# A change to a kernel

A Trainium2 kernel in Tile. Each change is traced through the code before it is run; then its result is given, and at the end why.

## The reference

~~~python
import jax, jax.numpy as jnp
from jax import lax
import numpy as np
D_MODEL = 1024
BATCH = 1
SEQ = 1024
DEPTH = 1
EPS = 1e-6
POOL_WINDOWS = (2, 4, 8, 16)
N_POOL_GROUPS = len(POOL_WINDOWS)
POOL_WIDTH = D_MODEL // 2
POOL_GC = POOL_WIDTH // N_POOL_GROUPS
HEAD_DIM = 64
N_Q_HEADS = (D_MODEL // 2) // HEAD_DIM
N_KV_HEADS = 2
GROUP = N_Q_HEADS // N_KV_HEADS
ATTN_WIDTH = N_Q_HEADS * HEAD_DIM
KV_WIDTH = N_KV_HEADS * HEAD_DIM
WINDOW = 128
BLOCK = 128
NEG_INF = -1e30
ROPE_THETA = 500000.0
ROT_DIM = HEAD_DIM // 4
N_BRANCHES = 2
GATE_WIDTH = N_BRANCHES * D_MODEL
IN_SPLITS = (POOL_WIDTH, POOL_WIDTH + ATTN_WIDTH, POOL_WIDTH + ATTN_WIDTH + KV_WIDTH,
             POOL_WIDTH + ATTN_WIDTH + 2 * KV_WIDTH)
IN_WIDTH = POOL_WIDTH + ATTN_WIDTH + 2 * KV_WIDTH + GATE_WIDTH
D_FF = 4 * D_MODEL
kernel_name = "hybrid_pool_swa_sink_gated_block"
def _rmsnorm(x, g):
    xf = x.astype(jnp.float32)
    r = lax.rsqrt(jnp.mean(xf * xf, axis=-1, keepdims=True) + EPS)
    return (xf * r * g.astype(jnp.float32)).astype(x.dtype)
def _partial_rotary(t, cos, sin):
    half = ROT_DIM // 2
    t1 = t[..., :half]
    t2 = t[..., half:ROT_DIM]
    c = cos[None, :, None, :].astype(t.dtype)
    s = sin[None, :, None, :].astype(t.dtype)
    return jnp.concatenate([t1 * c - t2 * s, t2 * c + t1 * s, t[..., ROT_DIM:]], axis=-1)
def _multiscale_pool(u, w_pool, pool_scale):
    B, S, _ = u.shape
    uf = u.astype(jnp.float32)
    cs = jnp.pad(jnp.cumsum(uf, axis=1), ((0, 0), (1, 0), (0, 0)))
    t = jnp.arange(S)
    pooled = []
    for gi, w in enumerate(POOL_WINDOWS):
        c = cs[..., gi * POOL_GC:(gi + 1) * POOL_GC]
        upper = c[:, 1:]
        lower = jnp.pad(c[:, :S + 1 - w], ((0, 0), (w - 1, 0), (0, 0)))
        count = jnp.minimum(t + 1, w).astype(jnp.float32)[None, :, None]
        pooled.append((upper - lower) / count)
    pooled = jnp.stack(pooled, axis=2)
    diff = (pooled - uf.reshape(B, S, N_POOL_GROUPS, POOL_GC)).astype(u.dtype)
    mixed = jnp.einsum('bsgc,gcd->bsgd', diff, w_pool)
    return mixed.reshape(B, S, POOL_WIDTH) * pool_scale
def _sliding_window_sink_attention(q, k, v, sinks):
    B, S = q.shape[0], q.shape[1]
    nb = S // BLOCK
    qb = q.reshape(B, nb, BLOCK, N_KV_HEADS, GROUP, HEAD_DIM)
    def with_prev(t):
        tb = t.reshape(B, nb, BLOCK, N_KV_HEADS, HEAD_DIM)
        prev = jnp.pad(tb[:, :-1], ((0, 0), (1, 0), (0, 0), (0, 0), (0, 0)))
        return jnp.concatenate([prev, tb], axis=2)
    kk = with_prev(k)
    vv = with_prev(v)
    scale = HEAD_DIM ** -0.5
    s = jnp.einsum('bnqhgd,bnkhd->bnhgqk', qb, kk).astype(jnp.float32) * scale
    qi = jnp.arange(BLOCK)[:, None]
    kj = jnp.arange(2 * BLOCK)[None, :]
    rel = qi + BLOCK - kj
    band = (rel >= 0) & (rel < WINDOW)
    has_prev = (jnp.arange(nb) > 0)[:, None, None] | (kj >= BLOCK)[None]
    valid = band[None] & has_prev
    s = jnp.where(valid[None, :, None, None], s, NEG_INF)
    sink = jnp.broadcast_to(sinks.astype(jnp.float32).reshape(1, 1, N_KV_HEADS, GROUP, 1, 1),
                            s.shape[:-1] + (1,))
    p = jax.nn.softmax(jnp.concatenate([s, sink], axis=-1), axis=-1)[..., :-1]
    o = jnp.einsum('bnhgqk,bnkhd->bnqhgd', p.astype(v.dtype), vv)
    return o.reshape(B, S, ATTN_WIDTH)
def setup_inputs(seed: int = 0) -> dict:
    key = jax.random.key(seed)
    ks = jax.random.split(key, 16)
    nrm = jax.random.normal
    f32 = jnp.float32
    def gain(k):
        return 1.0 + 0.1 * nrm(k, (DEPTH, D_MODEL), f32)
    return {
        "x": nrm(ks[0], (BATCH, SEQ, D_MODEL), f32),
        "g_mix_pre": gain(ks[1]),
        "w_in": nrm(ks[2], (DEPTH, D_MODEL, IN_WIDTH), f32) * D_MODEL ** -0.5,
        "b_in": 0.02 * nrm(ks[3], (DEPTH, IN_WIDTH), f32),
        "w_pool": nrm(ks[4], (DEPTH, N_POOL_GROUPS, POOL_GC, POOL_GC), f32) * POOL_GC ** -0.5,
        "pool_scale": 1.0 + 0.1 * nrm(ks[5], (DEPTH, POOL_WIDTH), f32),
        "attn_sinks": 0.5 * nrm(ks[6], (DEPTH, N_Q_HEADS), f32),
        "w_branch_pool": nrm(ks[7], (DEPTH, POOL_WIDTH, D_MODEL), f32) * POOL_WIDTH ** -0.5,
        "w_branch_attn": nrm(ks[8], (DEPTH, ATTN_WIDTH, D_MODEL), f32) * ATTN_WIDTH ** -0.5,
        "w_out": nrm(ks[9], (DEPTH, D_MODEL, D_MODEL), f32) * D_MODEL ** -0.5,
        "g_mix_post": gain(ks[10]),
        "g_mlp_pre": gain(ks[11]),
        "w_up": nrm(ks[12], (DEPTH, D_MODEL, D_FF), f32) * D_MODEL ** -0.5,
        "w_down": nrm(ks[13], (DEPTH, D_FF, D_MODEL), f32) * D_FF ** -0.5,
        "g_mlp_post": gain(ks[14]),
    }
def reference(x, g_mix_pre, w_in, b_in, w_pool, pool_scale, attn_sinks, w_branch_pool,
              w_branch_attn, w_out, g_mix_post, g_mlp_pre, w_up, w_down, g_mlp_post):
    B, S, _ = x.shape
    pos = jnp.arange(S, dtype=jnp.float32)
    inv_freq = ROPE_THETA ** (-jnp.arange(0, ROT_DIM, 2, dtype=jnp.float32) / ROT_DIM)
    ang = pos[:, None] * inv_freq[None, :]
    cos, sin = jnp.cos(ang), jnp.sin(ang)
    for l in range(DEPTH):
        h = _rmsnorm(x, g_mix_pre[l])
        proj = jnp.einsum('bsd,de->bse', h, w_in[l]) + b_in[l]
        u_pool, q, k, v, gates = jnp.split(proj, IN_SPLITS, axis=-1)
        y_pool = _multiscale_pool(u_pool, w_pool[l], pool_scale[l])
        q = _partial_rotary(q.reshape(B, S, N_Q_HEADS, HEAD_DIM), cos, sin)
        k = _partial_rotary(k.reshape(B, S, N_KV_HEADS, HEAD_DIM), cos, sin)
        v = v.reshape(B, S, N_KV_HEADS, HEAD_DIM)
        y_attn = _sliding_window_sink_attention(
            q.reshape(B, S, N_KV_HEADS, GROUP, HEAD_DIM), k, v, attn_sinks[l])
        g = jax.nn.sigmoid(gates.astype(jnp.float32)).astype(x.dtype)
        g_pool, g_attn = g[..., :D_MODEL], g[..., D_MODEL:]
        merged = (g_pool * jnp.einsum('bsc,cd->bsd', y_pool, w_branch_pool[l])
                  + g_attn * jnp.einsum('bsc,cd->bsd', y_attn, w_branch_attn[l]))
        mix = jnp.einsum('bsd,de->bse', merged, w_out[l])
        x = x + _rmsnorm(mix, g_mix_post[l])
        h2 = _rmsnorm(x, g_mlp_pre[l])
        ff = jnp.einsum('bsf,fd->bsd',
                        jnp.square(jax.nn.relu(jnp.einsum('bsd,df->bsf', h2, w_up[l]))), w_down[l])
        x = x + _rmsnorm(ff, g_mlp_post[l])
    return x
_drawn_inputs = setup_inputs
def setup_inputs(seed=0):
    import zlib
    import numpy as np
    out = dict(_drawn_inputs(seed))
    spreads = {}
    factors = {'b_in': 3.3, 'attn_sinks': 8.0}
    for name, (base, spread) in spreads.items():
        noise = np.random.default_rng([zlib.crc32(name.encode()), seed]).standard_normal(out[name].shape)
        drawn = base * np.exp(spread * noise) if base else spread * noise
        out[name] = __import__('jax').numpy.asarray(drawn.astype(out[name].dtype))
    for name, factor in factors.items():
        out[name] = (out[name] * factor).astype(out[name].dtype)
    return out
~~~

## The kernel

This version passes the check below. Parts that the changes do not touch are left out, as marked.

~~~python
import numpy as np
from contextlib import ExitStack
import concourse.bass as bass
import concourse.tile as tile
from concourse import mybir
from concourse._compat import with_exitstack
F32 = mybir.dt.float32
F32R = mybir.dt.float32r
AF = mybir.ActivationFunctionType
ALU = mybir.AluOpType
AX = mybir.AxisListType
P = 128
S = 1024
D = 1024
NT = S // P
NK = D // P
EPS = 1e-6
NEG = -1e30
WINDOWS = (2, 4, 8, 16)
NH = 8
HD = 64
ROT = 16
THETA = 500000.0
F = 4096
NF = F // P
HEAD_ORDER = (0, 4, 1, 5, 2, 6, 3, 7)
PASSES = ((0, 0), (0, 1), (1, 0))
C_ID = 0
C_MASK = C_ID + P
C_COS = C_MASK + 2 * P
C_SIN = C_COS + NT * 8
C_CNT = C_SIN + NT * 8
C_N = C_CNT + 16
V_G = 0
V_BU = V_G + 8
V_BG = V_BU + 4
V_PS = V_BG + 16
V_GM = V_PS + 4
V_N = V_GM + 8
@with_exitstack
def block_kernel(ctx: ExitStack, tc, xt, x, consts, vecs, sinks, b_qkv, g_post, g_mlp_post,
# ... lines 42 to 44 left out
    cp = ctx.enter_context(tc.tile_pool(name="cp", bufs=1))
    bcp = ctx.enter_context(tc.tile_pool(name="bcp", bufs=2))
    st = ctx.enter_context(tc.tile_pool(name="st", bufs=3))
    wp = ctx.enter_context(tc.tile_pool(name="wp", bufs=6))
    sp = ctx.enter_context(tc.tile_pool(name="sp", bufs=3))
    psa_pool = tc.tile_pool(name="psa", bufs=1, space=bass.MemoryType.PSUM)
# ... lines 51 to 56 left out
    def nm(s):
        cnt[0] += 1
        return f"{s}_{cnt[0]}"
    def stage(shape):
        return st.tile([P] + shape, F32, tag="st", name=nm("st"))
    def wslot(shape):
        return wp.tile([P] + shape, F32R, tag="wh", name=nm("wh"))
    yp_pool = tc.tile_pool(name="yy", bufs=4, side="right")
    yy = yp_pool.__enter__()
    ga_ = ctx.enter_context(tc.tile_pool(name="ga", bufs=6))
    ap_pool = tc.tile_pool(name="ap", bufs=1)
    ap_ = ap_pool.__enter__()
    def at(tag, bufs, shape, dt=F32):
        return ap_.tile([P] + shape, dt, tag=tag, name=nm(tag), bufs=bufs)
    def bank(tag, shape=None):
        return psum["pool"].tile([P] + (shape or [512]), F32, tag=tag, name=nm(tag), bufs=psum["bufs"][tag])
    def small(n=8, tag="sm"):
        return sp.tile([P, n], F32, tag=tag, name=nm(tag))
    def flat(t):
        return t.rearrange("p a b -> p (a b)")
    def f32(ap):
        return ap.bitcast(F32)
    def split(hi, lo, src, eng=dve, first=None):
        if first is None:
            act.copy(hi, src)
        else:
            first.tensor_copy(hi, src)
        eng.tensor_tensor(lo, src, f32(hi), ALU.subtract)
# ... lines 85 to 99 left out
    ROOT_D = D ** -0.5
# ... lines 101 to 119 left out
    cst = cp.tile([P, C_N], F32, name="cst")
    vec = cp.tile([P, V_N], F32, name="vec")
    ssq = cp.tile([P, NT], F32, name="ssq")
    ms1 = cp.tile([P, NT], F32, name="ms1")
    eps_y = cp.tile([P, NT], F32, name="eps_y")
    cp.tile([P, 40], F32, name="room")
    snk = cp.tile([P, NH], F32, name="snk")
    nsnk = cp.tile([P, NH], F32, name="nsnk")
    r1 = cp.tile([P, NT], F32, name="r1")
    eps = cp.tile([P, 1], F32, name="eps")
    dve.memset(eps, EPS)
    pad = sp.tile([P, 32], F32, name="pad", bufs=1)
# ... lines 132 to 140 left out
    def bcast(src, n):
        t = bcp.tile([P, 1024], F32, tag="bc", name=nm("bc"))
        nc.sync.dma_start(t[:, :n], src.unsqueeze(0).broadcast_to([P, n]))
        return t
    xpool = tc.tile_pool(name="xp", bufs=16, side="right", reuse_waits="tile")
# ... lines 146 to 148 left out
    zeros = xp.tile([P, 2, 512], F32R, tag="x", name="zeros")
    dve.memset(f32(zeros[:, 0, :]), 0.0)
    def mm_q(n, k, bq):
        for j, (xh, h) in enumerate(PASSES):
            pe.matmul(bq, xs_[k][n // 4][:, xh, n % 4 * P:(n % 4 + 1) * P], wq[k][:, h, :],
                      start=k == 0 and j == 0, stop=k == NK - 1 and j == 2)
    def bkv_of(n):
        return bkv[n // 2 * 2][:, n % 2, :] if n < 4 else bkv[n][:, 0, :]
    def mm_kv(n, k, joint=False):
        for j, (xh, h) in enumerate(PASSES):
            pe.matmul(bkv_of(n), xs_[k][n // 4][:, xh, n % 4 * P:(n % 4 + 1) * P],
                      wkv[k // 2][:, h, k % 2, :], start=k == 0 and j == 0 and not (joint and n % 2),
                      stop=k == NK - 1 and j == 2 and not (joint and n % 2 == 0))
# ... lines 162 to 167 left out
    def token_square(n):
        t = at("s8", 3, [D])
        nc.sync.dma_start(t, x[n])
        act.activation(t, t, AF.Square, accum_out=ssq[:, n:n + 1])
    def cast_x(t, xs, gk, c, o):
        d = slice(c.start - o, c.stop - o)
        act.activation(t[:, 0, d], xs[:, c], AF.Identity, scale=gk)
        dve.scalar_tensor_tensor(t[:, 1, d], xs[:, c], gk, f32(t[:, 0, d]), ALU.mult, ALU.subtract)
    QUARTER, FIRST, SECOND = slice(0, 128), slice(0, 512), slice(512, 1024)
    REST = slice(128, 512)
    owed_x = []
    for k in range(NK):
        xs = at("s4", 4, [S])
        ws = stage([768]) if k else ws_first
        if k == 0:
# ... lines 183 to 185 left out
            nc.sync.dma_start(ws[:, 512:], w_qkv[k][:, 512:])
        elif k == 1:
            nc.sync.dma_start(xs[:, FIRST], xt[k][:, FIRST])
            nc.sync.dma_start(ws, w_qkv[k])
# ... lines 190 to 192 left out
        if k < 2:
            owed_x.append((k, xs))
        elif k == 2:
            for k_, x_ in owed_x:
                nc.sync.dma_start(x_[:, SECOND], xt[k_][:, SECOND])
        halves_ = [xp.tile([P, 2, 512], F32R, tag="x", name=nm("x")) for _ in range(2)]
        gk = vec[:, V_G + k:V_G + k + 1]
        q = wslot([2, 512]) if k < 6 else ga_.tile([P, 2, 512], F32R, tag="ga", name=nm("wq"))
        if k % 2 == 0:
            wkv.append(ga_.tile([P, 2, 2, 256], F32R, tag="ga", name=nm("wkv")))
# ... lines 203 to 236 left out
    def pre_qkv(n):
        tf = yy.tile([P, 1024], F32, tag="y", name=nm("y")) if n in (2, 3) else at("qkv", 3, [1024])
# ... lines 239 to 247 left out
        b = sp.tile([P, 10, 2, 8], F32, tag="rb", name=nm("rb"), bufs=1)
# ... lines 249 to 254 left out
    def split_v(src, tag, bufs):
        t = at(tag, bufs, [2, 2, HD], F32R)
        split(t[:, :, 0, :], t[:, :, 1, :], src, pool, pool)
        return t.rearrange("p a l d -> p a (l d)")
# ... lines 259 to 283 left out
    SCALE = HD ** -0.5
    def wide(ap):
        return ap.unsqueeze(1).unsqueeze(1).broadcast_to([P, 2, 2, P])
# ... lines 287 to 304 left out
    def score_prev(n, g):
        s4, other = prev.pop((n, g))
        dve.copy_predicated(s4, wide(from_prev), other)
    def softmax_max(n):
        s8 = scores[n].rearrange("p a b k -> p (a b) k")
        nmx, es, den = (sp.tile([P, NH], F32, tag=t, name=nm(t)) for t in ("nmx", "es", "den"))
        dve.tensor_reduce(nmx, s8, AX.X, ALU.max)
        dve.scalar_tensor_tensor(nmx, nmx, -SCALE, nsnk, ALU.mult, ALU.min)
        dve.tensor_tensor(es, snk, nmx, ALU.add)
        soft[n] = s8, nmx, es, den
    def softmax_exp(n, heads):
        s8, nmx, es, den = soft[n]
        if heads[0] == 0:
            act.activation(es, es, AF.Exp)
        for h in heads:
            act.activation(s8[:, h], s8[:, h], AF.Exp, scale=SCALE, bias=nmx[:, h:h + 1], accum_out=den[:, h:h + 1])
    def softmax_scale(n):
        s8, nmx, es, den = soft.pop(n)
        dve.tensor_tensor(den, den, es, ALU.add)
        dve.reciprocal(den, den)
        dve.tensor_tensor(s8, s8, den.unsqueeze(2).broadcast_to([P, NH, P]), ALU.mult)
    probs = {}
    def attend_t(n):
        s8 = scores.pop(n)
        pt = [at("s4", 4, [NH, P], F32R) for _ in range(2)]
        for kv in range(2):
            b = bank("at", [4, P])
            for m in range(4):
                pe.transpose(b[:, m], s8[:, kv, m], ident)
            split(*(t[:, 4 * kv:4 * kv + 4] for t in pt), b)
        probs[n] = pt, None
    def attend_own(n):
        if n:
            pt = probs[n][0]
            pc = [at("s4", 4, [NH, P], F32R) for _ in range(2)]
            for t, s in zip(pc, pt):
                dve.tensor_tensor(t, f32(s), own_t.unsqueeze(1).broadcast_to([P, NH, P]), ALU.mult)
            probs[n] = pt, pc
    def attend_v(n):
        pt, pc = probs.pop(n)
        yt = yy.tile([P, 2, 4, P], F32, tag="y", name=nm("yt"))
# ... lines 346 to 357 left out
    rb = bcp.tile([P, 1024], F32, tag="bc", name="rb_all")
    def make_rb():
        nc.sync.dma_start(r_dram.rearrange("n p -> p n"), r1)
        nc.sync.dma_start(rb, r_dram.rearrange("n p -> (n p)").unsqueeze(0).broadcast_to([P, S]))
    def load_w(src, shape):
        ws = stage(shape)
        nc.sync.dma_start(ws, src)
        hi, lo = wslot(shape), wslot(shape)
        split(hi, lo, ws)
        return hi, lo
    def mm_fm(bs, whi, wlo, rhs, nk):
        for k in range(nk):
            for th in range(2):
                for hl in range(2):
                    pe.matmul(bs[th], whi[:, k, :], rhs(k, hl, th), start=k == 0 and hl == 0, stop=False)
            for th in range(2):
                pe.matmul(bs[th], wlo[:, k, :], rhs(k, 0, th), start=False, stop=k == nk - 1)
    def xr(k, hl, th):
        return xs_[k][th][:, hl, :]
    OPERAND = {1: "B11", 2: "B21", 3: "B22", 4: "T4", 5: "T1", 6: "T2", 7: "T3"}
    class Pairs:
        def __init__(self, src, big, result, close_first, close0, close1):
            self.src, self.big, self.result = src, big, result
            self.close_first, self.close0, self.close1 = close_first, close0, close1
            self.X = {n: [None] * 4 for n in OPERAND.values()}
            self.raw, self.w, self.sums, self.f0, self.b1 = {}, {}, {}, {}, {}
        def sum_tile(self, p):
            return ga_.tile([P, 2, 4, P], F32, tag="ga", name=nm("ws"))
        def load(self, f, t=None):
            t = stage([NK, P]) if t is None else t
            nc.sync.dma_start(t, self.src[f])
            self.raw[f] = t
        def operand(self, p, i):
            r0, r1_ = self.raw[2 * p], self.raw.get(2 * p + 1)
            if i in (5, 6, 3):
# ... lines 393 to 396 left out
                if i == 6:
                    dve.tensor_tensor(s2, src, r0[:, :4], ALU.subtract)
                    src = s2
                elif i == 3:
                    src = r0[:, 4:]
                    dve.tensor_tensor(src, src, s2, ALU.subtract)
            elif i == 7:
                src = r0[:, :4]
                dve.tensor_tensor(src, r0[:, :4], r1_[:, :4], ALU.subtract)
# ... lines 406 to 410 left out
        def prepare(self, p):
            self.load(2 * p)
            self.operand(p, 1)
            self.operand(p, 2)
        def mm(self, b, p, i, kts=range(4), after=False):
            w, xo = self.w[p, i], self.X[OPERAND[i]]
            for kt in kts:
                for j, (wh, xh) in enumerate(PASSES):
                    pe.matmul(b, w[:, wh, kt, :], xo[kt][:, xh, :], start=not after and kt == 0 and j == 0,
                              stop=kt == 3 and j == 2, skip_group_check=after)
        def m1(self, p, b, f=None):
            self.b1[p] = b
            self.mm(b, p, 1)
            self.f0[p] = self.result() if f is None else f
            act.copy(self.f0[p][:, 512:], b)
        def m2(self, p):
            b = self.b1.pop(p)
            self.mm(b, p, 2, after=True)
            self.close_first(self.f0[p][:, :512], b)
# ... lines 430 to 461 left out
    def flush(todo):
        while todo:
            todo.pop(0)()
    def ar(shape):
        return ga_.tile([P] + shape, F32R, tag="ga", name=nm("ar"))
    def load_u(gi):
        ws = stage([NK, P])
        nc.sync.dma_start(ws, w_u[gi])
        def parts():
            wu[gi] = wslot([NK, P]), wslot([NK, P])
            split(*wu[gi], ws)
        between[1].append(parts)
    def load_wb(gi):
        ws = stage([D])
        nc.sync.dma_start(ws, w_bp[gi])
        def parts():
            hi, lo = wb[gi] = wslot([D]), wslot([D])
            sc = vec[:, V_PS + gi:V_PS + gi + 1]
            act.activation(hi, ws, AF.Identity, scale=sc)
            dve.scalar_tensor_tensor(lo, ws, sc, f32(hi), ALU.mult, ALU.subtract)
        between[0].append(parts)
    def u_half(gi, th):
        if th == 0:
            ut[gi] = ga_.tile([P, S], F32, tag="ga", name=nm("u"))
# ... lines 486 to 502 left out
    def wb_half(gi, dj):
        if dj == 0:
            wt[gi] = ga_.tile([P, D], F32, tag="ga", name=nm("wt"))
# ... lines 506 to 511 left out
        def out():
            act.copy(t[:, sl], b)
            if dj == 1:
                nc.sync.dma_start(wbp_dram[:, :, gi, :].rearrange("m c n -> c m n"),
                                  t.rearrange("c (m n) -> c m n", n=P))
        between[dj].append(out)
    ut, wt, wpts, held = {}, {}, [], [False]
    def others():
# ... lines 520 to 540 left out
        wpt = bcp.tile([P, 2, 4, P], F32R, tag="bc", name="wpt")
# ... lines 542 to 552 left out
    def release():
        held[0] = False
        while len(held) > 1:
            flush(between[held.pop()])
    stream = others()
    owed = [0.0]
    def fill(t):
        owed[0] += t
        while owed[0] > 0:
            c = next(stream, None)
            if c is None:
                owed[0] = 0.0
                return
            owed[0] -= c
    def window_sums(step):
        for gi in (1, 0, 2, 3):
            if 1 << step < WINDOWS[gi]:
                src, dst = (sum_dram[gi][step - 1] if step else u_dram[gi]), sum_dram[gi][step]
                if step:
                    pool.dma_start(dst, src, max_dma_last_dim=4096)
                pool.dma_start(dst[:, 1 << step:], src[:, :S - (1 << step)], accum_op=ALU.add)
    def pool_in(gi, u, t):
        w, bias = WINDOWS[gi], vec[:, V_BU + gi:V_BU + gi + 1]
        act.activation(u, u, AF.Identity, bias=bias)
        edge = t[:, :w - 1]
        dve.scalar_tensor_tensor(edge, edge, float(w), cst[:, C_CNT:C_CNT + w - 1], ALU.mult, ALU.mult)
        act.activation(t, t, AF.Identity, bias=bias, scale=1.0 / w)
        dve.tensor_tensor(u, t, u, ALU.subtract)
    def y_place():
        return flat(yy.tile([P, 2, 512], F32, tag="y", name=nm("t")))
    def gate_first(f, b):
        dve.tensor_tensor(f, b, rb[:, :512], ALU.mult)
    def gate_close(m, f):
        act.activation(f, f, AF.Sigmoid, bias=vec[:, V_BG + m:V_BG + m + 1])
        nc.scalar.dma_start(z_dram[m], f)
    def gate_close0(m, f):
        dve.tensor_tensor(f[:, 512:], f[:, 512:], rb[:, 512:], ALU.mult)
        gate_close(m, f)
    def gate_close1(m, f):
        dve.tensor_tensor(f, f, rb, ALU.mult)
        gate_close(m, f)
    def gate_result():
        return flat(yy.tile([P, 2, 512], F32, tag="y", name=nm("z")))
    gt = Pairs(w_g, ar, gate_result, gate_first, gate_close0, gate_close1)
    raw_x = {}
    def load_x(kt, place):
        for k in (kt, 4 + kt):
            t = place()
            nc.sync.dma_start(t, xt[k])
            raw_x.setdefault(kt, []).append(t)
    def build_gate(kt, place):
        ab = raw_x.pop(kt)
        act.activation(ab[0], ab[0], AF.Identity, scale=vec[:, V_G + kt:V_G + kt + 1])
        gb = vec[:, V_G + 4 + kt:V_G + 5 + kt]
        a0, a1, b0, b1 = (t[:, th * 512:(th + 1) * 512] for t in ab for th in range(2))
        dve.tensor_tensor(a0, a1, a0, ALU.subtract)
        dve.scalar_tensor_tensor(a1, b1, gb, a1, ALU.mult, ALU.subtract)
        dve.scalar_tensor_tensor(b1, b1, gb, a0, ALU.mult, ALU.subtract)
        dve.scalar_tensor_tensor(b0, b0, gb, b1, ALU.mult, ALU.subtract)
        yield
        for name, src in (("T2", b1), ("T1", a0), ("T3", a1), ("T4", b0)):
            t = place()
            split(t[:, 0, :], t[:, 1, :], src)
            gt.X[name][kt] = t
        yield
    for kt in range(4):
        for n, (k, th) in (("B11", (kt, 0)), ("B21", (4 + kt, 0)), ("B22", (4 + kt, 1))):
            gt.X[n][kt] = xs_[k][th]
    LOW, HIGH = range(4), range(4, 8)
    with tc.manual_schedule(engines={mybir.EngineType.PE, mybir.EngineType.DVE, mybir.EngineType.Activation}):
        rsqrt(r1, ssq, NT)
        make_rb()
        act.activation(warm, r1[:, :1], AF.Exp)
        pre_qkv(0)
        pre_qkv(1)
        pre_qkv(2)
        fill(7.0)
        post_qkv(0)
        fill(2.8)
        score(0, 0)
        score_prev(0, 0)
        pre_qkv(3)
        fill(1.0)
        score(0, 1)
        score_prev(0, 1)
        fill(0.7)
        post_qkv(1)
        softmax_max(0)
        fill(1.4)
        softmax_exp(0, range(3))
        fill(1.8)
        score(1, 0)
        score_prev(1, 0)
        softmax_exp(0, range(3, 8))
        post_qkv(2)
        fill(0.7)
        score(1, 1)
        softmax_scale(0)
        score_prev(1, 1)
        softmax_max(1)
        fill(3.7)
        for n in range(NT):
            attend_t(n)
            if n == 0:
                softmax_exp(1, LOW)
            if n + 2 < NT:
                score(n + 2, 0)
            if n + 1 < NT:
                softmax_exp(n + 1, HIGH)
            if n + 2 < NT:
                score_prev(n + 2, 0)
            attend_own(n)
            if n + 1 < NT:
                softmax_scale(n + 1)
            flush(late)
            held[0] = n == 4
            fill(3.6)
            if n + 2 < NT:
                score(n + 2, 1)
                score_prev(n + 2, 1)
                softmax_max(n + 2)
            if n + 3 < NT:
                post_qkv(n + 3)
            release()
            if n + 2 < NT:
                softmax_exp(n + 2, LOW)
            if n == 6:
                load_x(0, lambda: at("qkv", 3, [S]))
            elif n == 7:
                gt.prepare(0)
            held[0] = True
            fill(3.0 if n == NT - 1 else 4.2)
            attend_v(n)
            release()
        gt.prepare(1)
        fill(1e3)
        flush(between[0])
        flush(between[1])
        gt.prepare(2)
        load_x(1, lambda: ga_.tile([P, S], F32, tag="ga", name=nm("xr")))
        for _ in build_gate(0, lambda: xp.tile([P, 2, 512], F32R, tag="x", name=nm("T"))):
            pass
    ap_pool.__exit__(None, None, None)
    psa_pool.__exit__(None, None, None)
    psum["pool"] = ctx.enter_context(tc.tile_pool(name="ps", bufs=4, space=bass.MemoryType.PSUM,
                                                reuse_waits="tile"))
    psum["bufs"] = {"at": 4, "mm": 4}
    gp_pool = tc.tile_pool(name="gp", bufs=17, reuse_waits="tile")
    gp = gp_pool.__enter__()
    def g32(shape):
        return gp.tile([P] + shape, F32, tag="g", name=nm("g"))
    def gr(shape):
        return gp.tile([P] + shape, F32R, tag="g", name=nm("gr"))
    def negate(names, kh, th):
        t = bcp.tile([P, 2, 512], F32, tag="bc", name=nm("neg"))
        nc.sync.dma_start(t, y_dram[th][:, 2 * kh:2 * kh + 2])
        act.activation(t, t, AF.Identity, scale=-1.0)
        for name in names:
            nc.scalar.dma_start(t_dram[name], t)
    def quad_sums():
        def add(name, src):
            pool.dma_start(t_dram[name], src, accum_op=ALU.add, max_dma_last_dim=4096)
        add("T3", y_dram[1][:, 2:4])
        add("T1", y_dram[0][:, 0:2])
        pool.dma_start(t_dram["T2"], t_dram["T3"], max_dma_last_dim=4096)
        add("T2", y_dram[0][:, 0:2])
        add("T4", t_dram["T2"])
    NG0, NHELD = 8, 6
    def first(p):
        gt.m1(p, bank("mm"), g32([S]) if 2 <= p < NHELD else None)
    def second(p):
        gt.m2(p)
        if p >= NHELD:
            nc.scalar.dma_start(z_dram[2 * p], gt.f0.pop(p))
    def later_builds():
        for kt in (1, 2, 3):
            yield from build_gate(kt, lambda: gr([2, 512]))
    with tc.manual_schedule(engines={mybir.EngineType.PE, mybir.EngineType.DVE, mybir.EngineType.Activation,
                                     mybir.EngineType.SP}):
        builds = later_builds()
        gt.load(6)
        gt.load(8)
        load_x(2, lambda: g32([S]))
        first(0)
        first(1)
        for p in range(NG0):
            if p + 3 < NG0:
                gt.operand(p + 3, 1)
            if p + 2 < NG0:
                first(p + 2)
            if p == 6:
                gt.operand(0, 7)
            if 1 <= p <= 6:
                next(builds)
            if p == 5:
                gt.operand(0, 6)
            second(p)
            if p + 3 < NG0:
                gt.operand(p + 3, 2)
            if p == 1:
                load_x(3, lambda: ga_.tile([P, S], F32, tag="ga", name=nm("xr")))
            if p + 5 < NG0:
                gt.load(2 * p + 10)
            elif p < 5:
                gt.load(p - 3)
            elif p == 6:
                gt.load(2)
                gt.load(3, g32([NK, P]))
            if p == 5:
                negate(("T1", "T3"), 0, 1)
            elif p == 7:
                negate(("T4",), 1, 0)
    quad_sums()
    for step in range(4):
        window_sums(step)
    def x32(shape):
        return xp.tile([P] + shape, F32, tag="x", name=nm("q"))
    def x_place(shape):
        return xp.tile([P] + shape, F32R, tag="x", name=nm("wo"))
    def b32(shape):
        return bcp.tile([P] + shape, F32, tag="bc", name=nm("ws"))
    class Halves:
        PRODUCT = {1: ("A11", "B11"), 2: ("A12", "B21"), 3: ("S4", "B22"), 4: ("A22", "T4"),
                   5: ("S1", "T1"), 6: ("S2", "T2"), 7: ("S3", "T3")}
        def __init__(self, w, quad, base):
            self.w, self.quad, self.base = w, quad, base
            self.raw, self.ops, self.wraw, self.wops, self.tmp, self.x = {}, {}, {}, {}, {}, {}
        def load(self, name):
            q = {"B11": (0, 0), "B21": (1, 0), "B22": (1, 1)}.get(name)
            self.raw[name] = x32([2, 512])
            nc.sync.dma_start(self.raw[name], self.quad(*q) if q else t_dram[name])
        def split(self, name, place):
            raw, (hi, lo) = self.raw.pop(name), (place([2, 512]), place([2, 512]))
            self.ops[name] = hi, lo
            if name in ("T1", "T4"):
                act.activation(hi, raw, AF.Identity, scale=-1.0)
                dve.scalar_tensor_tensor(lo, raw, -1.0, f32(hi), ALU.mult, ALU.subtract)
            else:
                split(hi, lo, raw)
        def load_w(self, p):
            r = stage([2, 4, P])
            nc.sync.dma_start(r, self.w[2 * p:2 * p + 2].rearrange("m p k n -> p m k n"))
            self.wraw[p] = r
        def weights(self, p):
            r = self.wraw.pop(p)
            a11, a12, a21, a22 = (r[:, m, 2 * k:2 * k + 2] for m in range(2) for k in range(2))
            t = b32([4, 2, P])
            dve.tensor_tensor(t[:, 0], a21, a22, ALU.add)
            dve.tensor_tensor(a21, a11, a21, ALU.subtract)
            dve.tensor_tensor(t[:, 1], t[:, 0], a11, ALU.subtract)
            dve.tensor_tensor(t[:, 2], a12, t[:, 1], ALU.subtract)
            rh, rl = wslot([4, 2, P]), wslot([4, 2, P])
            sh, sl = ar([3, 2, P]), ar([3, 2, P])
            def splits():
                split(rh, rl, r.rearrange("p m (h k) n -> p (m h) k n", h=2))
                split(sh, sl, t[:, :3])
            self.wops[p] = {n: (h[:, i], l[:, i]) for n, h, l, i in (
                ("A11", rh, rl, 0), ("A12", rh, rl, 1), ("S3", rh, rl, 2), ("A22", rh, rl, 3),
                ("S1", sh, sl, 0), ("S2", sh, sl, 1), ("S4", sh, sl, 2))}
            return splits
        def mm(self, b, p, i, after=False):
            wn, xn = self.PRODUCT[i]
            w, xo = self.wops[p][wn], self.ops[xn]
            for kt in range(2):
                for j, (wh, xh) in enumerate(PASSES):
                    pe.matmul(b, w[wh][:, kt, :], xo[xh][:, kt, :], start=not after and kt == 0 and j == 0,
                              stop=kt == 1 and j == 2, skip_group_check=after)
        def bank(self, p):
            return bank("at" if p % 2 == 0 else "mm")
        def first(self, p):
            z = zg[self.base, p]
            x, t = self.bank(p), g32([2, 512])
            self.x[p], self.tmp[p] = x, t
            self.mm(x, p, 1)
            act.copy(t[:, 0], x)
            b = self.bank(p)
            self.mm(b, p, 2)
            dve.tensor_tensor(t[:, 1], t[:, 0], b, ALU.add)
            dve.tensor_tensor(z[0][:, 0], z[0][:, 0], t[:, 1], ALU.mult)
        def rest(self, p, sides, between):
            z, x, t, t2 = zg[self.base, p], self.x.pop(p), self.tmp.pop(p), g32([2, 512])
            y = self.bank(p)
            self.mm(y, p, 5)
            act.copy(t2[:, 0], y)
            sides[0]()
            self.mm(x, p, 6, True)
            act.copy(t[:, 0], x)
            sides[1]()
            self.mm(y, p, 3, True)
            dve.tensor_tensor(t[:, 0], t[:, 0], y, ALU.add)
            dve.tensor_tensor(z[1][:, 0], z[1][:, 0], t[:, 0], ALU.mult)
            sides[2]()
            self.mm(x, p, 7, True)
            dve.tensor_tensor(t2[:, 0], t2[:, 0], x, ALU.add)
            dve.tensor_tensor(z[1][:, 1], z[1][:, 1], t2[:, 0], ALU.mult)
            sides[3]()
            between()
            self.mm(x, p, 4, True)
            dve.tensor_tensor(z[0][:, 1], z[0][:, 1], x, ALU.mult)
    ba = Halves(w_ba, lambda kh, th: y_dram[th][:, 2 * kh:2 * kh + 2], 8)
    zg, ysp, dif = {}, {}, {}
    def gate_pair(base, j):
        zg[base, j] = [g32([2, 512]) for _ in range(2)]
        for th, t in enumerate(zg[base, j]):
            nc.sync.dma_start(t, z_dram[base + 2 * j:base + 2 * j + 2, :, th * 512:(th + 1) * 512]
                              .rearrange("m p n -> p m n"))
    def branch(w, rhs, base, m):
        if m % 2 == 0:
            gate_pair(base, m // 2)
        z = zg[base, m // 2]
        whi, wlo = load_w(w, [4, P])
        bs = [bank("mm"), bank("mm")]
        mm_fm(bs, whi, wlo, rhs, 4)
        for th in range(2):
            dve.tensor_tensor(z[th][:, m % 2], z[th][:, m % 2], bs[th], ALU.mult)
    def pool_load(gi):
        dif[gi] = [yy.tile([P, S], F32, tag="y", name=nm("d")) for _ in range(2)]
        for t, src in zip(dif[gi], (u_dram[gi], sum_dram[gi][-1])):
            nc.sync.dma_start(t, src)
    def pool_split(gi):
        hi = xp.tile([P, S], F32R, tag="x", name=nm("yphi"))
        lo = xp.tile([P, S], F32R, tag="x", name=nm("yplo"))
        u, t = dif.pop(gi)
        pool_in(gi, u, t)
        split(hi, lo, u)
        ysp[gi] = hi, lo
    W_Q = {(a, b): w_o[4 * b:4 * b + 4, :, 512 * a:512 * a + 512] for a in range(2) for b in range(2)}
    def wo_load(quad, place, behind=None):
        ts = [place([2, 512]) for _ in range(2)]
        for t in ts if behind else ():
            pool.tensor_copy(t[:, 0, :1], behind[:, 0, :1])
        for j, t in enumerate(ts):
            nc.sync.dma_start(t, W_Q[quad][2 * j:2 * j + 2].rearrange("k p n -> p k n"))
        return ts
    def wo_add(ts, quad):
        for j, t in enumerate(ts):
            pool.dma_start(t, W_Q[quad][2 * j:2 * j + 2].rearrange("k p n -> p k n"), accum_op=ALU.add)
    def a32(shape):
        return ga_.tile([P] + shape, F32, tag="ga", name=nm("s1"))
    def bc32(shape):
        return bcp.tile([P] + shape, F32, tag="bc", name=nm("s3"))
    def xq32():
        return flat(x32([2, 512]))
    def nothing():
        pass
    PAIR = (6, 7, 5, 4, 3)
    with tc.manual_schedule(engines={mybir.EngineType.SP, mybir.EngineType.Pool}):
        extra = {(4, 2): lambda: w_todo.append(ba.weights(0)),
                 (5, 3): lambda: ba.load("B11"), (5, 4): lambda: (ba.load("B21"), ba.split("B11", x_place)),
                 (6, 0): lambda: (ba.load("B22"), ba.split("B21", x_place)),
                 (6, 2): lambda: (ba.load("T1"), ba.split("B22", gr)),
                 (7, 0): lambda: (w_todo.pop()(), w_todo.append(ba.weights(1))),
                 (7, 1): lambda: (ba.load("T2"), ba.split("T1", gr)),
                 (7, 2): lambda: (ba.load("T3"), ba.split("T2", x_place)),
                 (7, 3): lambda: (ba.load("T4"), ba.split("T3", x_place))}
        w_todo = []
        for i in (5, 4, 3):
            gt.operand(0, i)
        for p in range(8):
            if NHELD <= p + 1 < 8:
                gt.f0[p + 1] = gate_result()
                nc.sync.dma_start(gt.f0[p + 1], z_dram[2 * p + 2])
            if p + 2 < 8:
                gt.load(2 * p + 4)
                gt.load(2 * p + 5, None if p in (0, 2) else g32([NK, P]))
            if p == 4:
                ba.load_w(0)
            elif p == 6:
                ba.load_w(1)
            elif p == 7:
                gate_pair(8, 0)
            order, steps = iter(PAIR), iter(range(9))
            def side():
                k = next(steps)
                if p < 7:
                    i = next(order, None)
                    if i:
                        gt.operand(p + 1, i)
                extra.get((p, k), nothing)()
            tag = "at" if p % 2 == 0 else "mm"
            gt.rest(p, gate_result(), bank(tag), bank(tag), bank(tag), side=side, b4=None if p else bank("mm"))
        ba.load_w(2)
        ba.first(0)
        w_todo.pop()()
        ba.split("T4", x_place)
        gate_pair(8, 1)
        ba.first(1)
        def w_next(p):
            if p + 2 < 4:
                w_todo.append(ba.weights(p + 2))
        def w_split(p):
            if w_todo:
                w_todo.pop()()
        for p in range(4):
            if p < 1:
                ba.load_w(p + 3)
            if p < 2:
                gate_pair(8, p + 2)
            pool_load(p)
            if p == 2:
                sums = wo_load((1, 0), a32)
            elif p == 3:
                wo_add(sums, (1, 1))
            ba.rest(p, (nothing if p < 0 else lambda: w_next(p), nothing, lambda: w_split(p),
                        lambda: pool_split(p)),
                    (lambda: ba.first(p + 2)) if p < 2 else nothing)
    gop, wop = {}, {}
    def split_pairs(srcs, place, behind=None):
        ops = [(place([2, 512]), place([2, 512])) for _ in srcs]
        for hi, _ in ops if behind else ():
            pool.tensor_copy(hi[:, 0, :1], behind[:, 0, :1])
        for (hi, lo), t in zip(ops, srcs):
            split(hi, lo, t)
        return ops
    def merge(j):
        for z, zp in zip(zg[8, j], zg.pop((0, j))):
            dve.tensor_tensor(z, z, zp, ALU.add)
    def merged(kh, th):
        return [zg[8, 2 * kh + j][th] for j in range(2)]
    b11, b12 = merged(0, 1), merged(0, 0)
    for m in range(8):
# ... lines 974 to 979 left out
        if m == 0:
            wop[1] = split_pairs(wo_load((0, 0), stage), x_place)
        elif m == 2:
            wop[5] = split_pairs(sums, x_place, zg[0, 1][1])
            wo_add(sums, (0, 0))
        elif m in (4, 6):
            j = m // 2 - 2
            gop.setdefault(1, []).extend(split_pairs(b11[j:j + 1], gr))
# ... lines 988 to 990 left out
    xqpool = tc.tile_pool(name="xq", bufs=4, side="right", reuse_waits="tile")
    xq = xqpool.__enter__()
    opool = tc.tile_pool(name="wo", bufs=12, side="right", reuse_waits="tile")
    wo = opool.__enter__()
    def o_place(shape):
        return wo.tile([P] + shape, F32R, tag="wo", name=nm("wo"))
    def xq_tile(shape, dt=F32R, name="x1"):
        return xq.tile([P] + shape, dt, tag="x1", name=nm(name))
    def yy_tile(shape, dt=F32R, name="x1"):
        return yy.tile([P] + shape, dt, tag="y", name=nm(name))
    def mean_sq(src_halves, junk_halves):
        a = small(2, "sq")
        for i in range(2):
            act.activation(junk_halves[i], src_halves[i], AF.Square, scale=ROOT_D, accum_out=a[:, i:i + 1])
        b = small()[:, :1]
        dve.tensor_scalar(b, a[:, 0:1], EPS, None, ALU.add)
        r = small(1, "rr")
        rsqrt_sum(r, a[:, 1:2], b)
        return r
    def halves(t):
        return t[:, :512], t[:, 512:]
    hs = [None] * NT
    def wo_mm(i, bs, after=False, blocks=()):
        for t in range(4):
            for kt in range(4):
                for j, (gh, wh) in enumerate(PASSES):
                    pe.matmul(bs[t], gop[i][kt // 2][gh][:, kt % 2, t * P:(t + 1) * P], wop[i][kt // 2][wh][:, kt % 2],
                              start=not after and kt == 0 and j == 0, stop=kt == 3 and j == 2, skip_group_check=after)
                if (t, kt) in blocks:
                    build_first(*blocks[t, kt])
            yield t
    def out_post(n, second):
        t = hs[n]
        src = t[:, :512], second
        xs = stage([D])
        nc.sync.dma_start(xs, x[n])
        r = mean_sq(src, (junk_o, junk_o))
        for dj in range(2):
            sl = slice(dj * 512, (dj + 1) * 512)
            dve.scalar_tensor_tensor(t[:, sl], src[dj], r, gpost_b[:, sl], ALU.mult, ALU.mult)
        dve.tensor_tensor(xs, xs, t, ALU.add)
        nc.sync.dma_start(x1_dram[n], xs)
        act.activation(t, xs, AF.Identity, scale=r1[:, n:n + 1])
    def square_x1(n):
        t = stage([D])
        nc.sync.dma_start(t, x1_dram[n])
        act.activation(t, t, AF.Square, scale=ROOT_D, accum_out=ms1[:, n:n + 1])
    def close_eps():
        dve.tensor_scalar(ms1, ms1, EPS, None, ALU.add)
        dve.tensor_tensor(eps_y, r1, r1, ALU.mult)
        dve.tensor_tensor(eps_y, eps_y, ms1, ALU.mult)
        dve.tensor_tensor(eps_y, eps_y, eps_y, ALU.mult)
        dve.tensor_scalar(eps_y, eps_y, EPS, None, ALU.mult)
    def gain(k):
        return vec[:, V_GM + k:V_GM + k + 1]
    def split_gain(t, src, k):
        act.activation(t[:, 0, :], src, AF.Identity, scale=gain(k))
        dve.scalar_tensor_tensor(t[:, 1, :], src, gain(k), f32(t[:, 0, :]), ALU.mult, ALU.subtract)
    raw = [None] * 4
    def tr_block(th, k, tag="at"):
        b = bank(tag, [4, P])
        for i in range(4):
            pe.transpose(b[:, i, :], hs[4 * th + i][:, k * P:(k + 1) * P], ident)
        return flat(b)
    def build_first(kt, h):
        if h == 0:
            raw[kt] = ga_.tile([P, 2, 512], F32, tag="ga", name=nm("raw"))
        k = 4 * h + kt
        b = tr_block(0, k, "at" if h else "mm")
        t = gr([2, 512])
        split_gain(t, b, k)
        act.activation(raw[kt][:, h, :], b, AF.Identity, scale=gain(k))
        X["B21" if h else "B11"][kt] = t
# ... lines 1064 to 1077 left out
    def second_parts(kt, parts):
        for name, src in parts:
            t = (xq_tile([2, 512], name=name) if kt == 0 else
                 fp.tile([P, 2, 512], F32R, tag="T", name=nm(name)))
            split(t[:, 0, :], t[:, 1, :], src)
            X[name][kt] = t
    def build_third(kt):
        second_parts(kt, (("T1", raw[kt][:, 0, :]), ("T4", raw[kt][:, 1, :])))
    def up_close_first(f, b):
        act.activation(f, b, AF.Relu)
    f_odd = {}
    def up_close0(m, f):
        act.activation(f[:, 512:], f[:, 512:], AF.Relu)
        act.activation(f, f, AF.Square)
        def store():
            g = f_odd.pop(m + 1)
            t = g32([2, 512])
            s4 = bcp.tile([P, 1024], F32, tag="bc", name=nm("s4"))[:, :512]
# ... lines 1096 to 1106 left out
    def flush():
        while stores:
            stores.pop()()
    def up_close1(m, f):
        act.activation(f, f, AF.Relu)
        act.activation(f, f, AF.Square)
        f_odd[m] = f
        nc.scalar.dma_start(f_dram[m // 2][:, 2:4, :], f.rearrange("p (a b) -> p a b", b=512))
    def up_big(shape):
        return yy_tile(shape, name="wx")
    class UpPairs(Pairs):
        def sum_tile(self, p):
            return bcp.tile([P, 2, 4, P], F32, tag="bc", name="ws_first") if p == 0 else super().sum_tile(p)
    up = UpPairs(w_up, up_big, lambda: g32([S]), up_close_first, up_close0, up_close1)
    X = up.X
# ... lines 1122 to 1142 left out
    junk_o = bcp.tile([P, 1024], F32, tag="bc", name="junk_o")[:, :512]
# ... lines 1144 to 1171 left out
    fpool = tc.tile_pool(name="fp", bufs=12, side="right", reuse_waits="tile")
    fp = fpool.__enter__()
    NP = NF // 2
    NF0 = 7
    A_OF = {1: 0, 7: 1, 2: 2, 4: 3, 5: 4, 6: 5, 3: 6}
    B_OF = {"B11": (0, 0), "B12": (0, 1), "B21": (1, 0), "B22": (1, 1)}
    NS = NF // 4
# ... lines 1179 to 1181 left out
    def f_block(c, s_):
        return f_rows[s_, c]
    def w_block(name, s_):
        h, dj = B_OF[name]
        return w_rows[s_, h][:, :, dj * 512:(dj + 1) * 512]
    for p in range(3, NF0):
        up.load(2 * p, fp.tile([P, NK, P], F32, tag="T", name=nm("wr")))
# ... lines 1189 to 1193 left out
    def first_kt(kt):
        up.mm(b6, 0, 6, (kt,))
        up.mm(b7, 0, 7, (kt,))
# ... lines 1197 to 1231 left out
    def load_pair(p):
        up.load(2 * p)
        up.load(2 * p + 1, g32([NK, P]))
    load_pair(1)
    up.rest(0, bcp.tile([P, S], F32, tag="bc", name="f1_first"), b6, b7, bank("at"), done=(6, 7),
            b4=bank("mm"))
    for p in range(1, NP):
# ... lines 1239 to 1255 left out
        if 4 <= p < 4 + NT:
            square_x1(p - 4)
        elif p == 4 + NT:
            close_eps()
        if not first:
# ... lines 1261 to 1269 left out
    rpool = tc.tile_pool(name="rp", bufs=24, side="right", reuse_waits="tile")
    rp = rpool.__enter__()
    dl = ctx.enter_context(tc.tile_pool(name="dl", bufs=16, reuse_waits="tile"))
    def acc4(name):
        return [dl.tile([P, 512], F32, tag="acc", name=nm(name), bufs=16) for _ in range(4)]
    def raw_tile():
        return dl.tile([P, 2, 512], F32, tag="raw", name=nm("raw"), bufs=4)
    sq = sp.tile([P, 2, NT], F32, tag="fsq", name="fsq", bufs=1)
    rr = sp.tile([P, NT], F32, tag="frr", name="frr", bufs=1)
    junk = dl.tile([P, 512], F32, tag="junk", name="junk", bufs=1)
    res, xf = {}, {}
    def resident(name, s_):
        t = rp.tile([P, 2, 512], F32, tag="w", name=nm(name))
        nc.sync.dma_start(t, w_block(name, s_))
        res[name, s_] = t
    def streamed(name, s_):
        t = raw_tile()
        nc.sync.dma_start(t, w_block(name, s_))
        return t
    def operands(i, s_):
        if i == 1 and s_ in early_raw:
            ft, wt = early_raw[s_]
        else:
            ft = raw_tile()
            nc.sync.dma_start(ft, f_block(A_OF[i], s_))
            if i == 1:
# ... lines 1296 to 1298 left out
                wt = res["B11", s_]
            elif i == 5:
                resident("B12", s_)
                wt = res["B11", s_]
                dve.tensor_tensor(wt, res["B12", s_], wt, ALU.subtract)
            elif i == 2:
                wt = streamed("B21", s_)
            elif i == 3:
                wt = res["B22", s_]
            elif i == 6:
                resident("B22", s_)
                wt = res["B11", s_]
                dve.tensor_tensor(wt, res["B22", s_], wt, ALU.subtract)
            elif i == 7:
                wt = res["B12", s_]
                dve.tensor_tensor(wt, res["B22", s_], wt, ALU.subtract)
# ... lines 1315 to 1322 left out
    def down_mm(i, s_, bs, after, order):
        for s2, k2, t in order:
            fo, wo_ = opers[i, s2]
            for j, (fh, wh) in enumerate(PASSES):
                pe.matmul(bs[t], fo[fh][:, k2, t * P:(t + 1) * P], wo_[wh][:, k2, :],
                          start=not after and s2 == 0 and k2 == 0 and j == 0,
                          stop=s2 == NS - 1 and k2 == 1 and j == 2, skip_group_check=after)
    def fin_sq(n, dj, v):
        act.activation(junk, v, AF.Square, scale=ROOT_D, accum_out=sq[:, dj, n:n + 1])
    def fin_gain(dj, o, v):
        dve.tensor_tensor(o, v, gfin_b[:, dj * 512:(dj + 1) * 512], ALU.mult)
    def fin_half(n, dj, v):
        fin_sq(n, dj, v)
        fin_gain(dj, v, v)
    def load_x1(n):
        t = rp.tile([P, 2, 512], F32, tag="w", name=nm("xf"))
        nc.sync.dma_start(flat(t), x1_dram[n])
        xf[n] = t
    def add_eps(ns, dj):
        dve.tensor_tensor(sq[:, dj, ns], sq[:, dj, ns], eps_y[:, ns], ALU.add)
    def fin_out(n, hv):
        for dj in (1, 0):
            o = xf[n][:, dj, :]
            dve.scalar_tensor_tensor(o, hv[dj][n % 4], rr[:, n:n + 1], o, ALU.mult, ALU.add)
            (nc.scalar if dj and n == NT - 1 else nc.sync).dma_start(out[n][:, dj * 512:(dj + 1) * 512], o)
    PRODUCTS = (1, 5, 6, 3, 7, 2, 4)
    LATE = 3
# ... lines 1350 to 1352 left out
    AHEAD = 2
    for j in range(1, AHEAD):
        operands(*steps[j])
    for j, (i, s_) in enumerate(steps):
# ... lines 1357 to 1369 left out
        if i != 4 or s_ < NS - LATE:
            down_mm(i, s_, bs, chained, [(s_, k2, t) for k2 in range(2) for t in range(4)])
            if s_ < NS - 1:
                continue
        elif s_ < NS - 1:
            continue
        for t in range(4):
            if i == 1:
                act.copy(u[t], bs[t])
            elif i == 5:
                act.copy(v[t], bs[t])
            elif i == 6:
                act.copy(c12[t], bs[t])
            elif i == 3:
                dve.tensor_tensor(c12[t], c12[t], bs[t], ALU.add)
                fin_half(t, 1, c12[t])
            elif i == 7:
                dve.tensor_tensor(v[t], v[t], bs[t], ALU.add)
                fin_half(4 + t, 1, v[t])
            elif i == 2:
                dve.tensor_tensor(u[t], u[t], bs[t], ALU.add)
                fin_sq(t, 0, u[t])
# ... lines 1392 to 1410 left out
    def fm(w, nm_):
        kk = w.shape[0] // P
        return c(w.reshape(kk, P, nm_, P).transpose(2, 1, 0, 3))
# ... lines 1414 to 1449 left out
def kernel(**inputs):
# ... lines 1451 to 1454 left out
    for name, arr in _layout(inputs):
        arrays[f"in_{name}_dram"] = np.ascontiguousarray(arr)
        args.append(nc.dram_tensor(f"in_{name}_dram", arr.shape, F32, kind="ExternalInput").ap())
    x1 = nc.dram_tensor("x1_dram", (NT, P, D), F32, kind="Internal").ap()
    spill = nc.dram_tensor("spill_dram", (34, P, S), F32, kind="Internal").ap()
    yd = nc.dram_tensor("y_dram", (2, P, 4, 512), F32, kind="Internal").ap()
    wbp = nc.dram_tensor("wbp_dram", (8, P, 4, P), F32, kind="Internal").ap()
    fd = nc.dram_tensor("f_dram", (NF // 2, P, 7, 512), F32, kind="Internal").ap()
    rd = nc.dram_tensor("r_dram", (NT, P), F32, kind="Internal").ap()
    out = nc.dram_tensor("out_0_dram", (NT, P, D), F32, kind="ExternalOutput").ap()
# ... lines 1465 to 1469 left out
~~~

## The check

Each version is built for the chip and then run in the instruction-level simulator with its race detector on. The run must end, and the outputs must be finite and agree with the reference within bounds. A version can fail by a data race, a semaphore race, a deadlock, NaN or inf, wrong values, a read of memory that it has not written, or a refusal by the build. The simulator fills memory that was never written with NaN and refuses most reads of bytes that still belong to an earlier tile. Tile gives a tile its slot at its first write; tiles of one tag take their slots in the order in which the code first writes them, while other ready work may be reordered; a deadlock over slots is found when the kernel is built.

## Change 1, to the kernel above

~~~diff
--- before.py
+++ after.py
@@ -758,9 +758,9 @@
             elif p == 6:
                 gt.load(2)
                 gt.load(3, g32([NK, P]))
-            if p == 5:
+            if p == 3:
                 negate(("T1", "T3"), 0, 1)
-            elif p == 7:
+            elif p == 5:
                 negate(("T4",), 1, 0)
     quad_sums()
     for step in range(4):
~~~

### Trace

1. The diff has one hunk with two lines, both in the `for p in range(NG0)` loop. `negate(("T1", "T3"), 0, 1)` moves from p == 5 to p == 3, and `negate(("T4",), 1, 0)` moves from p == 7 to p == 5. Each call touches one `bcp` tile (tag `bc`, 2 slots, 4 KiB per partition), a load on SP, one `activation` on ACT, and stores on the ACT queue into `t_dram`. No shape, PSUM bank or index changes.

2. Who writes the source? `nc.sync.dma_start(t, y_dram[th][:, 2 * kh:2 * kh + 2])` reads `y_dram`. Its writer is not printed; part of `attend_v` is left out. The last `attend_v(n)` call, n = 7, stands in the first manual section, before `gt.prepare(1)` and before this loop begins. Nothing printed in the loop writes `y_dram`: `first`, `second`, `operand` calls, `load` and `next(builds)` work on weights, gate results and x. The reads at p = 3 and p = 5 therefore still follow every printed place that could produce those bytes, and Tile generates the completion wait for a load after a store.

3. Which slot of `bc` does the first negated tile take? `rb` ("rb_all") occupies one slot from `make_rb` on, and the closes read it well past this loop. `wpt`, created in `others()`, uses the other; `fill(1e3)` exhausts that stream in the first section, so its uses precede the loop. From rb on, first-write order in the tag stays rb, wpt, neg1, neg2, then the later ones. At p = 3 neg1 waits only for the users of `wpt`, which are earlier in program order. The printed loop writes no other `bc` tile; some `operand` lines are left out, though `sum_tile` takes `ga`.

4. Can neg2 deadlock SP, since SP is now in manual order and more loads follow it? SP runs: before the loop f = 6, 8 and x(2); p = 0: 10; p = 1: x(3), 12; p = 2: 14; p = 3: 0, neg1; p = 4: 1; p = 5: neg2; p = 6: 2, 3; p = 7: nothing. neg2 needs neg1's slot, so it waits for the ACT negate of p = 3 and the two stores of T1 and T3. That ACT work sits behind the ACT work of p ≤ 3.

5. Does the ACT work up to p = 3 need an SP load issued after neg2? `gt.operand(6, 1)` and `gt.operand(6, 2)` at p = 3 use raw f = 12, loaded at p = 1. `first(5)` uses operands of pair 5, from f = 10, loaded at p = 0. `next(builds)` at p = 3 is kt = 2, from `load_x(2)` before the loop. All precede neg2 on SP. The loads that now follow neg2, f = 2 and f = 3, serve pair 1 in later code. Nothing that neg2 waits for sits behind it.

6. Does neg1 on SP sit behind something that needs ACT past its own negate? `gt.load(0)` at p = 3 takes the `st` slot of f = 10, whose readers are `operand(5, 1)` and `operand(5, 2)` at p = 2. At p = 4, `gt.load(1)` takes the slot of f = 12, read last by `operand(6, 2)` at p = 3, which precedes the negate in ACT order. ACT waits at the negate only for neg1's load, already issued. The chain runs one way.

7. Are the destinations free that early? `negate` writes whole T1, T3, T4 entries. Where `t_dram` lies is not printed; `spill` has 34 entries, and z (16), u (4), window sums (1 + 2 + 3 + 4 = 10) and T (4) add to exactly 34, consistent with no sharing. The accumulating consumers in `quad_sums()` come after the loop: T3, T1, then T2 from T3, then T4 from T2. Each still follows its negate, and accumulation needs the earlier DMA's completion, which the Trainium skill also demands; Tile's dependency on the same DRAM bytes supplies it.

8. Operand legality is untouched: an SBUF `activation` in place with scale -1.0, plain float32 DMAs from SP and ACT. The `g`, `ga` and `st` orders are the same as before, since `negate` takes none of those tags.

9. The riskiest new access is the SP load of neg2 at p = 5, now ahead of `gt.load(2)`; it closes because its slot depends only on `negate(("T1", "T3"), 0, 1)` at p = 3, whose own inputs all come earlier on SP. No fault was found on the printed lines; the forecast is a pass with the two negations simply earlier.

Verdict before the run: it passes the check (chance of passing: 93 in 100).

### Result

The version passed the check.

## Why change 1 passed

A near version produced NaN or inf:

~~~text
NonfiniteError: spill_dram has 131072 nan elements, 100%
~~~

From that version to this one:

~~~diff
--- before.py
+++ after.py
@@ -759,7 +759,7 @@
                 gt.load(2)
                 gt.load(3, g32([NK, P]))
-            if p == 99:
+            if p == 3:
                 negate(("T1", "T3"), 0, 1)
-            elif p == 99:
+            elif p == 5:
                 negate(("T4",), 1, 0)
     quad_sums()
~~~

The easiest break is the accumulation in `quad_sums()`. `add("T3", ...)`, `add("T1", ...)` and `add("T4", ...)` use `accum_op=ALU.add`, so each reads its destination first. The first full write of T1, T3 and T4 is `nc.scalar.dma_start(t_dram[name], t)` in `negate`, and T2 is copied from T3.

What keeps it right is that `if p == 3:` and `elif p == 5:` are values that `range(NG0)`, 0 to 7, really takes, and that `quad_sums()` follows the loop. The moved call reads `y_dram`, for which the loop prints no writer. Its `bc` slot is free of `wpt`, whose stream `fill(1e3)` drained. The second tile waits only for the first tile's negate and stores, whose inputs are all loaded earlier on SP.

The near version wrote `p == 99` twice, so neither call ran. The adds then read never-written DRAM, which the simulator fills with NaN. Its message counts 131072 elements, 128 × 1024, which is one entry of `spill_dram`. The entry is not named; T3 is likely, as the source of the copy into T2.

The deciding rule comes from the code and the check's NaN fill: an accumulating DMA needs its destination written beforehand.

On a chip. No chip run of this version is shown, and a pass in the simulator leaves that open.

The trace in hindsight. The forecast held for the right cause. Step 7 decided it: the negations still write T1, T3 and T4 before `quad_sums()`. Steps 3 to 6 close the slot and SP-order risk. Recounted: three `st` slots do put f = 0 on f = 10's slot and f = 1 on f = 12's, and 16 + 4 + 10 + 4 is 34. 

Step 2 rested on `attend_v`, which is partly left out, for the writer of `y_dram`; the pass settles that in the simulator. Step 7 inferred that `t_dram` lies in `spill`; the near version's message fits that, since it names `spill_dram` and one entry's worth of elements.

To carry over. When the call that first fills an accumulation's destination moves to another trip of a loop, check that the loop takes that trip, that source and slot are free by then, and that it still precedes the accumulating DMA.
